# A change to a kernel

A Trainium2 kernel in Tile. Each change is traced through the code before it is run; then its result is given, and at the end why.

## The inputs

From the reference program:

~~~python
D_MODEL = 1024
BATCH = 1
SEQ = 256
DEPTH = 1
CONV_CH = D_MODEL // 2
CONV_K = 31
CONV_GROUPS = 8
POOL_CH = D_MODEL // 2
POOL_WINDOWS = (2, 4, 8, 16)
N_POOL_GROUPS = len(POOL_WINDOWS)
POOL_GROUP_CH = POOL_CH // N_POOL_GROUPS
POOL_GROUP_OUT = D_MODEL // N_POOL_GROUPS
N_BRANCH = 2
COL_A_VAL = CONV_CH
COL_A_GATE = 2 * CONV_CH
COL_POOL = 2 * CONV_CH + POOL_CH
COL_GATE_A = COL_POOL + D_MODEL
IN_COLS = COL_POOL + N_BRANCH * D_MODEL
D_FF = ((8 * D_MODEL // 3 + 127) // 128) * 128
FFN_K = 3
ALPHA = (2.0 * DEPTH) ** 0.25
BETA = (8.0 * DEPTH) ** -0.25
LN_EPS = 1e-5
N_MOD = 6
DEPTH_2 = 2
N_MIXERS = 3
GDN_DK = 128
GDN_DV = 128
GDN_HEADS = D_MODEL // GDN_DK
GDN_CONV = 4
GDN_CHUNK = 64
GDN_QK = GDN_HEADS * GDN_DK
GDN_V = GDN_HEADS * GDN_DV
GDN_IN = 2 * GDN_QK + 2 * GDN_V + 2 * GDN_HEADS
MOBA_DH = 128
MOBA_HEADS = D_MODEL // MOBA_DH
MOBA_BLOCK = 256
MOBA_TOPK = 3
MOBA_QBLOCK = 16
ROPE_THETA = 500000.0
ROPE_DIMS = MOBA_DH // 4
RET_DK = 256
def setup_inputs(seed=0):
    out = dict(first_inputs(seed))
    for name, value in second_inputs(seed + 1).items():
        if name != "x":
            out[name + "_2"] = value
    return out
def setup_inputs(seed=0):
    import zlib
    import numpy as np
    out = dict(_drawn_inputs(seed))
    spreads = {}
    factors = {'b_ada': 8.0,
     'b_dw_a': 8.0,
     'ln_a_g': 8.0,
     'ln_a_b': 49.013,
     'pool_scale': 8.0,
     'b_dw_f': 8.0,
     'a_norm_g_2': 22.712}
    for name, (base, spread) in spreads.items():
        noise = np.random.default_rng([zlib.crc32(name.encode()), seed]).standard_normal(out[name].shape)
        drawn = base * np.exp(spread * noise) if base else spread * noise
        out[name] = jnp.asarray(drawn.astype(out[name].dtype))
    for name, factor in factors.items():
        out[name] = (out[name] * factor).astype(out[name].dtype)
    return out
~~~

## The kernel

This version passes the check below. Parts that the changes do not touch are left out, as marked.

~~~python
from contextlib import ExitStack
import numpy as np
import concourse.bass as bass
import concourse.tile as tile
from concourse import mybir
from concourse._compat import with_exitstack
F32 = mybir.dt.float32
F32R = mybir.dt.float32r
AF = mybir.ActivationFunctionType
OP = mybir.AluOpType
PSUM = bass.MemoryType.PSUM
S = 256
D = 1024
KT = D // 128
CONV_K = 31
POOL_WINDOWS = (2, 4, 8, 16)
ALPHA = 2.0 ** 0.25
ALPHA2 = 4.0 ** 0.25
DFF = 2816
FT = DFF // 128
NH = 8
LN_EPS = 1e-5
NORM_EPS = 1e-6
BIG = 1e30
C_ID, C_U, C_US, C_NM, C_CS = 0, 128, 256, 384, 512
C_PW = C_CS + 512
C_W = C_PW + 3
C_BAND = C_W
C_ALL = C_BAND + 4 * 384
# ... lines 30 to 55 left out
    def __init__(self, parts, a, b, kind, axis=None, rows=128):
        self.parts, self.a, self.b, self.kind, self.rows = parts, a, b, kind, rows
        self.subs = [Sub(self, i, axis) for i in range(2 if axis else 1)]
        self.loaded = False
class Sub:
    def __init__(self, chunk, i, axis):
        self.chunk, self.i, self.axis = chunk, i, axis
        self.split = self.done = False
class Stream:
    def __init__(self, nc, ctx, tc, chunks, R, H, LA):
        self.nc, self.ch, self.R, self.H, self.LA = nc, chunks, R, H, LA
        self.raw_p = ctx.enter_context(tc.tile_pool(name="raw", bufs=R))
        self.hi_p = ctx.enter_context(tc.tile_pool(name="whi", bufs=H))
        self.lo_p = ctx.enter_context(tc.tile_pool(name="wlo", bufs=H))
        self.subs = [u for c in chunks for u in c.subs]
        self.ssub = [(i, u) for i, u in enumerate(self.subs) if u.chunk.kind == "s"]
        self.pos = self.nl = self.ns = 0
        self.hold_split = True
    def _load(self, c):
        c.raw = self.raw_p.tile([128, 2048], F32, tag="raw", name="raw")
        c.view = c.raw[:, 0:c.a * c.b].rearrange("p (a b) -> p a b", a=c.a)
        for sl, src in c.parts:
            self.nc.sync.dma_start(c.view if sl is None else c.view[:, :, sl], src)
        c.loaded = True
    def _split(self, u):
        c = u.chunk
        na, nb = c.a, c.b
        raw = c.view
# ... lines 84 to 89 left out
        hi = self.hi_p.tile([128, 1024], F32R, tag="whi", name="whi")
        lo = self.lo_p.tile([128, 1024], F32R, tag="wlo", name="wlo")
# ... lines 92 to 96 left out
    def pump(self):
        while True:
            go = False
            if self.nl < len(self.ch):
                j = self.nl - self.R
                if j < 0 or all(u.split or u.done for u in self.ch[j].subs):
                    self._load(self.ch[self.nl])
                    self.nl += 1
                    go = True
            if self.ns < len(self.ssub):
                i, u = self.ssub[self.ns]
                j = self.ns - self.H
                if u.chunk.loaded and i <= self.pos + self.LA and (j < 0 or self.ssub[j][1].done):
                    self._split(u)
                    self.ns += 1
                    go = True
            if not go:
                return
    def next(self):
        self.pump()
        u = self.subs[self.pos]
        assert u.chunk.loaded and (u.chunk.kind != "s" or u.split), (self.pos, u.chunk.kind)
        self.pos += 1
        return u
    def done(self, u):
        u.done = True
        self.pump()
class Side:
    def __init__(self):
        self.tasks = []
    def add(self, gen):
        self.tasks.append([gen, 1])
    def tick(self):
        for t in list(self.tasks):
            t[1] -= 1
            if t[1] <= 0:
                try:
                    t[1] = next(t[0]) or 1
                except StopIteration:
                    self.tasks.remove(t)
    def drain(self):
        while self.tasks:
            self.tick()
class HL:
    def __init__(self, pairs, per):
        self.pairs, self.per = pairs, per
    def _at(self, w, kt, n):
        t = self.pairs[kt // self.per][w]
        i = kt % self.per
        return t[:, i, :] if n == 1 else t[:, i:i + n, :]
    def h(self, kt, n=1):
        return self._at(0, kt, n)
    def l(self, kt, n=1):
        return self._at(1, kt, n)
@with_exitstack
def model_kernel(ctx, tc, a, R=3, H=6, LA=4):
    nc = tc.nc
    v_, s_, g_, t_ = nc.vector, nc.scalar, nc.gpsimd, nc.tensor
    ctx.enter_context(tc.manual_schedule())
    chunks = []
    def wsrc(w, r0, nk, c0, n):
        return w[r0:r0 + nk * 128, c0:c0 + n].rearrange("(k p) n -> p k n", p=128)
    def add(kind, w, r0, nk, c0, n, axis=None):
        chunks.append(Chunk([(None, wsrc(w, r0, nk, c0, n))], nk, n, kind, axis))
    def add_T(w, c0, kind="s"):
        add(kind, w, 0, KT, c0, 256, "n")
    def add_N(w, nchunk, kind="s"):
        for j in range(nchunk):
            add(kind, w, j * 256, 2, 0, D, "k")
    def add_N512(w, c0, c1):
        for kk in range(2):
            chunks.append(Chunk([(slice(0, 256), wsrc(w, kk * 512, 4, c0, 256)),
                                 (slice(256, 512), wsrc(w, kk * 512, 4, c1, 256))] if c1 != c0 + 256 else
                                [(None, wsrc(w, kk * 512, 4, c0, 512))], 4, 512, "s", "k"))
    w_ada, w_in = a["w_ada"][0], a["w_in"][0]
    def ffn_chunks(w13, w2):
        add_N512(w13, 0, DFF)
        for j in range(1, 11):
            add_T(w13, j * 256)
            add_T(w13, DFF + j * 256)
        add_N(w2, 11)
    for j in range(6, 14):
        add_T(w_in, j * 256, "f")
    for j in range(2):
        add("f", a["w_pw_a"][0], 0, 4, j * 512, 512, "n")
    chunks.append(Chunk([(None, a["w_pool"][0].rearrange("g p n -> p g n"))], 4, 256, "f", "k"))
    add_N(a["w_out"][0], 4, "f")
    ffn_chunks(a["w_up"][0], a["w_down"][0])
    aw = a["a_w_in_2"][0]
    add_N512(aw, 3 * D, 3 * D + 256)
    add("s", aw, 0, KT, 4096, 16)
    for j in range(4):
        add_T(aw, j * 256)
        add_T(aw, D + j * 256)
    for j in range(4):
        add_T(aw, 2 * D + j * 256)
    add_N512(aw, 3 * D + 512, 3 * D + 768)
    add_N(a["a_w_out_2"][0], 4)
    ffn_chunks(a["f_w13_2"][0], a["f_w2_2"][0])
    bq = a["b_w_qkv_2"][0]
    add_N512(bq, 2 * D, 2 * D + 256)
    for j in range(4):
        add_T(bq, j * 256)
        add_T(bq, D + j * 256)
    add_N512(bq, 2 * D + 512, 2 * D + 768)
    add_N(a["b_w_out_2"][0], 4)
    ffn_chunks(a["f_w13_2"][1], a["f_w2_2"][1])
    const = ctx.enter_context(tc.tile_pool(name="const", bufs=1))
    xp = ctx.enter_context(tc.tile_pool(name="xp", bufs=1))
    gbp = ctx.enter_context(tc.tile_pool(name="gbp", bufs=1))
    hhp = ctx.enter_context(tc.tile_pool(name="hhp", bufs=1))
    sm = ctx.enter_context(tc.tile_pool(name="sm", bufs=4))
    psA = ctx.enter_context(tc.tile_pool(name="psA", bufs=4, space=PSUM))
    psB = ctx.enter_context(tc.tile_pool(name="psB", bufs=4, space=PSUM))
    def bank_a(name="acc"):
        return psA.tile([128, 512], F32, tag="acc", name=name)
    def bank_b(name="pb"):
        return psB.tile([128, 512], F32, tag="pb", name=name)
    ct = const.tile([128, C_W], F32, name="ct")
    cT = const.tile([128, 8], F32, name="cT")
    x = xp.tile([128, 2, D], F32, name="x")
    ident = ct[:, C_ID:C_ID + 128]
    U = ct[:, C_U:C_U + 128]
    US = ct[:, C_US:C_US + 128]
    NM = ct[:, C_NM:C_NM + 128]
    mhalf = ct[:, C_PW:C_PW + 1]
    phalf = ct[:, C_PW + 1:C_PW + 2]
    pm16 = ct[:, C_PW + 2:C_PW + 3]
    ones = const.tile([128, 128], F32, name="ones")
    cols = const.tile([128, 3 * 128 + 96], F32, name="cols")
    modT = const.tile([128, 48], F32, name="modT")
    b_adaT = cols[:, 0:48]
    b_dwaT = cols[:, 48:52]
    lnagT = cols[:, 52:56]
    lnabT = cols[:, 56:60]
    pscT = cols[:, 60:68]
    b_dwfT = cols[:, 68:112]
    w_dwaT = cols[:, 128:252].rearrange("p (j c) -> p j c", c=4)
    aconvT = cols[:, 384:480].rearrange("p (j c) -> p j c", c=24)
    def wdwf_col(j, t):
        r = j * 44 + t
        return cols[:, 252 + r - 128:253 + r - 128] if r >= 128 else cols[:, 256 + r:257 + r]
    W = Stream(nc, ctx, tc, chunks, R, H, LA)
    side = Side()
    tick = side.tick
    GB = {}
    def load_gb(key, gsrc, bsrc):
        gt = gbp.tile([128, D], F32, tag="g", name="gt")
        bt = gbp.tile([128, D], F32, tag="b", name="bt")
        nc.sync.dma_start(gt, gsrc.partition_broadcast(128))
        nc.sync.dma_start(bt, bsrc.partition_broadcast(128))
        GB[key] = (gt, bt)
    ROW = {}
    def ada_fold(jobs):
        for k in range(KT):
            for acc, ts in jobs:
                w = ts[k // 4][:, k % 4, :]
                if k == 0:
                    v_.tensor_scalar(acc, w, cT[:, 0:1], None, op0=OP.mult)
                else:
                    v_.scalar_tensor_tensor(acc, w, cT[:, k:k + 1], acc, OP.mult, OP.add)
    def ada_cols(acc, n, t, plus):
        pb = bank_b("mod")
        for i in range(n):
            t_.matmul(pb[:, i:i + 1], acc[:, i * 128:(i + 1) * 128], ones[:, 0:1], start=True, stop=True)
        if plus:
            v_.scalar_tensor_tensor(modT[:, t:t + n], pb[:, 0:n], 1.0, b_adaT[:, t:t + n], OP.add, OP.add)
        else:
            v_.tensor_add(modT[:, t:t + n], pb[:, 0:n], b_adaT[:, t:t + n])
    def ada_row_start(m, pool):
        ROW[m] = pool.tile([128, D], F32, tag="row", name="row", bufs=1)
        nc.sync.dma_start(ROW[m], a["b_ada"][0][m * D:(m + 1) * D].partition_broadcast(128))
    def ada_row(acc, m, j):
        pb = bank_b("row")
        t_.matmul(pb[:, 0:256], ones, acc, start=True, stop=True)
        sl = slice(j * 256, (j + 1) * 256)
        v_.tensor_add(ROW[m][:, sl], pb[:, 0:256], ROW[m][:, sl])
    def rstd_of(mv):
        v_.tensor_scalar(mv[:, 2:3], mv[:, 1:2], LN_EPS, None, op0=OP.add)
        g_.tensor_tensor(mv[:, 3:4], mv[:, 2:3], mhalf, OP.pow)
        return mv[:, 0:1], mv[:, 3:4]
    def ln_stats(y):
        st = sm.tile([128, 2, 6], F32, tag="st", name="st")
        for b in range(2):
            v_.bn_stats(st[:, b, :], y[:, b * 512:(b + 1) * 512])
        mv = sm.tile([128, 4], F32, tag="mv", name="mv")
        v_.bn_aggr(mv[:, 0:2], st)
        return rstd_of(mv)
    def h_tiles():
        return HL([(hhp.tile([128, KT, 256], F32R, tag="hh", name="hh"),
                    hhp.tile([128, KT, 256], F32R, tag="hl", name="hl"))], KT)
    def hl_write(dh, dl, src):
        s_.activation(dh, src, AF.Copy)
        v_.tensor_sub(dl, src, dh.bitcast(F32))
    def to_T(src, half, out, mod=None, pool=None):
        ts = slice(half * 128, (half + 1) * 128)
        for b in range(2):
# ... lines 294 to 298 left out
            if mod is not None:
                sc, sh = mod
                full = pool.tile([128, 4, 128], F32, tag="full", name="full", bufs=1)
# ... lines 302 to 307 left out
    def mm_T(out, wh, wl, n0, X, nk):
        for k in range(nk):
            w1, w2 = wh[:, k, n0:n0 + 128], wl[:, k, n0:n0 + 128]
            t_.matmul(out, w1, X.h(k), start=(k == 0), stop=False)
            t_.matmul(out, w1, X.l(k), start=False, stop=False)
            t_.matmul(out, w2, X.h(k), start=False, stop=(k == nk - 1))
    def mm_Tf(out, w, n0, X, nk):
        for k in range(nk):
            t_.matmul(out, w[:, k, n0:n0 + 128], X[:, k, :], start=(k == 0), stop=(k == nk - 1))
    def pair_T(X, f32=False):
        pb = bank_b()
        for i in range(2):
            u = W.next()
            o = pb[:, i * 256:(i + 1) * 256]
            if f32:
                mm_Tf(o, u.chunk.view, i * 128, X, KT)
            else:
                mm_T(o, u.wh, u.wl, 0, X, KT)
            W.done(u)
            tick()
        return pb
    def mm_N(out, wh, wl, X, kt, half, first, last):
        ts = slice(half * 128, (half + 1) * 128)
        lh, ll = X.h(kt)[:, ts], X.l(kt)[:, ts]
        t_.matmul(out, lh, wh, start=first, stop=False)
        t_.matmul(out, lh, wl, start=False, stop=False)
        t_.matmul(out, ll, wh, start=False, stop=last)
    def stage_N(X, nk, tail, part1, part2, f32=False, before=None):
        acc = [[bank_a() for _ in range(2)] for _ in range(2)]
        def step(u, kt, half, b):
            sl = slice(b * 512, (b + 1) * 512)
            o = acc[half][b]
            if f32:
                t_.matmul(o, X[:, kt, half * 128:(half + 1) * 128], u.chunk.view[:, u.i, sl],
                          start=(kt == 0), stop=(kt == nk - 1))
            else:
                mm_N(o, u.wh[:, 0, sl], u.wl[:, 0, sl], X, kt, half, kt == 0, kt == nk - 1)
        for kt in range(nk - tail):
            if before and kt in before:
                before[kt]()
            u = W.next()
            for half in range(2):
                for b in range(2):
                    step(u, kt, half, b)
                if half == 0:
                    tick()
            W.done(u)
            tick()
        side.drain()
        held = [None] * tail
        for b in range(2):
            for i in range(tail):
                if b == 0:
                    held[i] = W.next()
                step(held[i], nk - tail + i, 0, b)
        part1(0, acc[0])
        for b in range(2):
            for i in range(tail):
                step(held[i], nk - tail + i, 1, b)
                if b == 1:
                    W.done(held[i])
        part2(0)
        part1(1, acc[1])
        return lambda: part2(1)
    def group_N512(X, mid, evict, mid2=None):
        us = []
        accs = [bank_a("n0"), bank_a("n1")]
        for half in range(2):
            for g in range(4):
                if half == 0:
                    us.append(W.next())
                u = us[g]
                for k in range(2):
                    kt = g * 2 + k
                    mm_N(accs[half], u.wh[:, k, :], u.wl[:, k, :], X, kt, half, kt == 0, kt == KT - 1)
                if half == 1:
                    W.done(u)
                if g == 1 or half == 1:
                    tick()
            if half == 0:
                evict(0, accs[0])
                if mid:
                    mid()
            else:
                evict(1, accs[1])
    def ln_affine(half, gb, mean, rstd):
        g, bt = GB[gb]
        xs = x[:, half, :]
        for b in range(2):
            sl = slice(b * 512, (b + 1) * 512)
            v_.scalar_tensor_tensor(xs[:, sl], xs[:, sl], mean, g[:, sl], OP.subtract, OP.mult)
        for b in range(2):
            sl = slice(b * 512, (b + 1) * 512)
            v_.scalar_tensor_tensor(xs[:, sl], xs[:, sl], rstd, bt[:, sl], OP.mult, OP.add)
    def res_part1(half, acc, gb, alpha, row=None, pool=None):
        xs = x[:, half, :]
        st = sm.tile([128, 2, 6], F32, tag="st", name="st")
        for b in range(2):
            sl = slice(b * 512, (b + 1) * 512)
            src = acc[b]
            if row is not None:
                src = pool.tile([128, 512], F32, tag="gm", name="gm", bufs=1)
                v_.tensor_mul(src, acc[b], row[:, sl])
            v_.scalar_tensor_tensor(xs[:, sl], xs[:, sl], alpha, src, OP.mult, OP.add)
            v_.bn_stats(st[:, b, :], xs[:, sl])
        mv = sm.tile([128, 4], F32, tag="mv", name="mv")
        v_.bn_aggr(mv[:, 0:2], st)
        mean, rstd = rstd_of(mv)
        ln_affine(half, gb, mean, rstd)
    with tc.tile_pool(name="blk1", bufs=1) as b1:
        with tc.tile_pool(name="pro", bufs=1) as pro:
            crow = pro.tile([8, 128], F32, name="crow")
            nc.sync.dma_start(crow, a["c"].rearrange("o (r p) -> (o r) p", p=128))
            nc.sync.dma_start(ct[:, C_ID:C_ID + 128], a["table"][:, C_ID:C_ID + 128])
            nc.sync.dma_start(ct[:, C_PW:C_W], a["table"][:, C_PW:C_W])
            for half in range(2):
                nc.sync.dma_start(x[:, half, :], a["x"][0, half * 128:(half + 1) * 128, :])
            rows = pro.tile([128, 3, 128], F32, name="rows")
            arow = pro.tile([96, 128], F32, name="arow")
            g_.memset(ones, 1.0)
            g_.memset(rows, 0.0)
            def put_rows(src, r0, n, at, col):
                nc.sync.dma_start(rows[at:at + n, col, :], src[r0:r0 + n])
            r2 = lambda ap: ap.rearrange("r (t p) -> (r t) p", p=128)
            wdwf = r2(a["w_dw_f"][0])
            badar = pro.tile([48, 128], F32, name="badar")
            nc.sync.dma_start(badar, r2(a["b_ada"]))
            adaK, winK = {}, {}
            def load_K(kt):
                t = W.raw_p.tile([128, 8, 256], F32, tag="raw", name="adak")
                for i, m in enumerate((1, 0)):
                    nc.sync.dma_start(t[:, :, i * 128:(i + 1) * 128], wsrc(w_ada, 0, KT, m * D + kt * 128, 128))
                w1 = W.hi_p.tile([128, 1024], F32, tag="whi", name="wk1")
                nc.sync.dma_start(w1, w_in[kt * 128:(kt + 1) * 128, 0:1024])
                w2 = W.lo_p.tile([128, 512], F32, tag="wlo", name="wk2")
                nc.sync.dma_start(w2, w_in[kt * 128:(kt + 1) * 128, 1024:1536])
                adaK[kt], winK[kt] = t, (w1, w2)
# ... lines 445 to 451 left out
            xnT = hhp.tile([128, KT, 256], F32, tag="hl", name="xnT")
            hF = hhp.tile([128, KT, 256], F32, tag="hh", name="hF")
            for half in range(2):
                mean, rstd = ln_stats(x[:, half, :])
                y = b1.tile([128, D], F32, tag="y", name="y", bufs=1)
# ... lines 457 to 466 left out
            def mod_a(kt):
                acc = b1.tile([128, 256], F32, tag="ada", name="acc", bufs=3)
                for k in range(KT):
                    for i in range(2):
                        o, w = acc[:, i * 128:(i + 1) * 128], adaK[kt][:, k, i * 128:(i + 1) * 128]
                        if k == 0:
                            v_.tensor_scalar(o, w, cT[:, 0:1], None, op0=OP.mult)
                        else:
                            v_.scalar_tensor_tensor(o, w, cT[:, k:k + 1], o, OP.mult, OP.add)
                return acc
            def mod_b(kt, acc):
                pb = bank_b("mod")
                for i in range(2):
                    t_.matmul(pb[:, i:i + 1], acc[:, i * 128:(i + 1) * 128], ones[:, 0:1], start=True, stop=True)
                v_.scalar_tensor_tensor(modT[:, 8 + kt:9 + kt], pb[:, 0:1], 1.0, b_adaT[:, 8 + kt:9 + kt], OP.add, OP.add)
                v_.tensor_add(modT[:, kt:kt + 1], pb[:, 1:2], b_adaT[:, kt:kt + 1])
                v_.tensor_scalar(hF[:, kt, :], xnT[:, kt, :], modT[:, 8 + kt:9 + kt], modT[:, kt:kt + 1], OP.mult, OP.add)
            mod_b(0, mod_a(0))
            for kt in range(KT):
# ... lines 486 to 493 left out
                for n, nt in enumerate(order):
                    if n == 4 and acc is not None:
                        mod_b(kt + 1, acc)
                    t_.matmul(kb[n // 2][:, (n % 2) * 256:(n % 2 + 1) * 256], w1[:, nt * 128:(nt + 1) * 128], hF[:, kt, :],
                              start=(kt == 0 and n % 2 == 0), stop=(kt == KT - 1), skip_group_check=True)
                if kt == 4:
# ... lines 500 to 509 left out
                    band = pro.tile([128, 4, 384], F32, name="band")
                    nc.sync.dma_start(band, a["table"][:, C_BAND:C_ALL].rearrange("p (g t) -> p g t", g=4))
            def p2(pb):
                return pb.rearrange("p (i t) -> p i t", i=2)
            va = pro.tile([128, 4, 30 + S], F32, tag="t1", name="va")
            uN = pro.tile([128, 2, 512], F32, tag="t2", name="uN")
            g_.memset(va[:, :, 0:30], 0.0)
            pr = bank_b()
            for i in range(3):
# ... lines 519 to 521 left out
            sg = pro.tile([128, 4, 256], F32, tag="cv", name="sg")
# ... lines 523 to 527 left out
            cv = pro.tile([128, 4, 256], F32, tag="cv2", name="cv")
            pf = pro.tile([128, 4, 256], F32, tag="t3", name="pf")
            sga = pro.tile([128, 8, 256], F32, name="sga")
            sgb = pro.tile([128, 8, 256], F32, name="sgb")
            sq = pro.tile([128, 4, 256], F32, name="sq")
            wm = pro.tile([128, 128], F32, name="wm")
            g_.memset(wm, 1.0 / 512)
            st = {}
            def pool_gen():
                for g in range(4):
                    if g % 2 == 0:
                        yield 1
                        pb = bank_b("band")
                    o = (g % 2) * 256
                    us = slice(g * 128, (g + 1) * 128)
                    t_.matmul(pb[:, o:o + 256], uN[:, 0, us], band[:, g, 0:256], start=True, stop=False)
                    t_.matmul(pb[:, o + 128:o + 256], uN[:, 1, us], band[:, g, 256:384], start=False, stop=True)
                    if g % 2 == 1:
                        s_.activation(pf[:, g - 1:g + 1, :], p2(pb), AF.Copy)
            def conv_gen():
# ... lines 548 to 568 left out
                rs = pro.tile([128, 256], F32, name="rs")
                v_.tensor_scalar(rs, pv[:, 0:256], LN_EPS, None, op0=OP.add)
                s_.activation(rs, rs, AF.Sqrt)
                rr = pro.tile([128, 256], F32, name="rr")
# ... lines 573 to 579 left out
            def ada_load(m, j):
                ts = []
                for i, (p, tag) in enumerate(((W.hi_p, "whi"), (W.lo_p, "wlo"))):
                    t = p.tile([128, 4, 256], F32, tag=tag, name="adat")
                    g_.dma_start(t, wsrc(w_ada, i * 512, 4, m * D + j * 256, 256))
                    ts.append(t)
                adat[m, j] = ts
            jobs = [(2, j) for j in range(4)] + [(4, j) for j in range(4)] + [(3, j) for j in range(4)]
            def ada_gen():
                for n in range(0, len(jobs), 2):
                    js = [(b1.tile([128, 256], F32, tag="ada", name="acc", bufs=3), adat.pop(jobs[n + i])) for i in range(2)]
# ... lines 591 to 610 left out
            mg = [pro.tile([128, 4, 256], F32, tag="t1", name="mg0"), pro.tile([128, 4, 256], F32, tag="cv", name="mg1")]
            for q in range(4):
# ... lines 613 to 616 left out
                W.done(u)
                tick()
                d = sga[:, 2 * q:2 * q + 2, :]
                v_.tensor_mul(d, d, p2(pb))
            for half in range(2):
# ... lines 622 to 634 left out
                W.done(u)
                tick()
            class MG:
                def __getitem__(self, i):
                    p, k, ts = i
                    return mg[k // 4][p, k % 4, ts]
            X = h_tiles()
            def up1(half, acc):
                res_part1(half, acc, "ln1", ALPHA, row=ROW[2], pool=b1)
                xs = x[:, half, :]
                mean, rstd = ln_stats(xs)
                y = b1.tile([128, D], F32, tag="y", name="y", bufs=1)
                v_.tensor_scalar(y, xs, mean, rstd, OP.subtract, OP.mult)
                st[half] = y
            mid = stage_N(MG(), 8, 4, up1, lambda half: to_T(st[half], half, X, (32, 24), b1), f32=True)
        def conv_ff(out, pb, t0):
            ps = [pb[:, i * 256:(i + 1) * 256] for i in range(2)]
            for i in range(2):
                s_.activation(out[:, i, :], ps[i], AF.Identity, scale=wdwf_col(2, t0 + i), bias=b_dwfT[:, t0 + i:t0 + i + 1])
            for sh in (1, 2):
                for i in range(2):
                    v_.scalar_tensor_tensor(out[:, i, sh:256], ps[i][:, 0:256 - sh], wdwf_col(2 - sh, t0 + i),
                                            out[:, i, sh:256], OP.mult, OP.add)
        with tc.tile_pool(name="ff", bufs=2) as ff, tc.tile_pool(name="fh", bufs=1) as fp:
            f = HL([(fp.tile([128, FT, 256], F32R, name="fh"), fp.tile([128, FT, 256], F32R, name="fl"))], FT)
            def gate_up(j, o0, o1):
                s_.activation(o1, o1, AF.Gelu_apprx_tanh)
                v_.tensor_mul(o0, o0, o1)
                hl_write(f.h(2 * j, 2), f.l(2 * j, 2), o0)
            def otile(part):
                return ff.tile([128, 2, 256], F32, tag=f"o{part}", name="o")
            nt = [None, None]
            def ev_up(half, acc):
                nt[half] = ff.tile([128, 512], F32, tag="nt", name="nt")
                s_.activation(nt[half], acc, AF.Copy)
# ... lines 670 to 683 left out
            def row_gen():
                ada_row_start(5, b1)
                ld = {}
                def load(i):
                    t = b1.tile([128, 4, 256], F32, tag="adx", name="adx", bufs=2)
                    g_.dma_start(t, wsrc(w_ada, (i % 2) * 512, 4, 5 * D + (i // 2) * 256, 256))
                    ld[i] = t
                load(0)
                load(1)
                yield 6
                for i in range(8):
                    if i % 2 == 0:
                        acc = b1.tile([128, 256], F32, tag="ada", name="acc", bufs=3)
# ... lines 697 to 724 left out
            X = h_tiles()
            mid = stage_N(f, FT, 4, lambda half, acc: res_part1(half, acc, "ln2", ALPHA, row=ROW[5], pool=b1),
                          lambda half: to_T(x[:, half, :], half, X))
    def ffn(X, mid, gb, last, gkey, gsrc):
        with tc.tile_pool(name="ff2", bufs=2) as ff, tc.tile_pool(name="fh2", bufs=1) as fp:
            f = HL([(fp.tile([128, FT, 256], F32R, name="fh"), fp.tile([128, FT, 256], F32R, name="fl"))], FT)
            nt = [None, None]
            def ev(half, acc):
                t = ff.tile([128, 256], F32, tag="nt", name="nt")
                s_.activation(t, acc[:, 0:256], AF.Silu)
                v_.tensor_mul(t, t, acc[:, 256:512])
                nt[half] = t
            def first():
                bk = bank_a("ut")
                for half in range(2):
                    for i in range(2):
                        c0 = i * 256 + half * 128
                        t_.transpose(bk[:, c0:c0 + 128], nt[half][:, i * 128:(i + 1) * 128], ident)
                    if half == 0:
                        yield 2
                hl_write(f.h(0, 2), f.l(0, 2), bk.rearrange("p (i t) -> p i t", i=2))
# ... lines 746 to 748 left out
            for j in range(1, 11):
                pb = pair_T(X)
                sg = ff.tile([128, 512], F32, tag="sg", name="sg")
# ... lines 752 to 756 left out
            def p1(half, acc):
                res_part1(half, acc, gb, ALPHA2)
                if last:
                    nc.sync.dma_start(a["out"][0, half * 128:(half + 1) * 128, :], x[:, half, :])
            mid = stage_N(f, FT, 4, p1, (lambda half: None) if last else (lambda half: to_T(x[:, half, :], half, out)))
        return out, mid
    def hv(pb):
        return pb.rearrange("p (h t) -> p h t", h=4)
    with tc.tile_pool(name="gd", bufs=1) as gd:
        dtb = gd.tile([128, 8], F32, name="dtb")
        nc.sync.dma_start(dtb, a["a_dt_bias_2"][0].partition_broadcast(128))
        nal = gd.tile([128, 8], F32, name="nal")
        nc.sync.dma_start(nal, a["a_a_log_2"][0].partition_broadcast(128))
        ngb = gd.tile([128, 128], F32, name="ngb")
        nc.sync.dma_start(ngb, a["a_norm_g_2"][0].partition_broadcast(128))
        zg = gd.tile([128, 2, 8, 128], F32, name="zg")
        def z_group(j, mid):
            def evict(half, p):
                z4 = zg[:, half, j * 4:j * 4 + 4, :]
                s_.activation(z4, hv(p), AF.Silu)
                g_.tensor_tensor(z4, z4, ngb[:, None, :].to_broadcast([128, 4, 128]), OP.mult)
            group_N512(X, mid, evict)
        z_group(0, mid)
        load_gb("l1a", a["ln1_g_2"][0], a["ln1_b_2"][0])
        def small(name):
            return gd.tile([128, 2, 8], F32, name=name)
# ... lines 783 to 785 left out
        gc = gd.tile([128, 24], F32, name="gc")
        ssb = gd.tile([128, 4, 8], F32, name="ssb")
        L0 = gd.tile([128, 8, 2, 256], F32, name="L0")
        L1 = gd.tile([128, 8, 2, 128], F32, name="L1")
        st = {}
        u = W.next()
        pba = bank_b("ba")
# ... lines 793 to 798 left out
        baT = gd.tile([16, 256], F32, name="baT")
        s_.activation(baT, pba[0:16, 0:256], AF.Copy)
        s_.activation(nal, nal, AF.Exp)
        def gates_gen():
# ... lines 803 to 805 left out
            ba = gd.tile([128, 2, 16], F32, name="ba")
# ... lines 807 to 830 left out
            for q in range(2):
                for half in range(2):
# ... lines 833 to 847 left out
                    s_.activation(d, d, AF.Exp)
                st["E", q] = True
        side.add(gates_gen())
        def conv4(tile0, out):
            pb = pair_T(X)
            ps = [pb[:, i * 256:(i + 1) * 256] for i in range(2)]
            for i in range(2):
                s_.activation(out[:, i, :], ps[i], AF.Copy, scale=aconvT[:, 3, tile0 + i:tile0 + i + 1])
            for sh in (1, 2, 3):
                for i in range(2):
                    t = tile0 + i
                    v_.scalar_tensor_tensor(out[:, i, sh:256], ps[i][:, 0:256 - sh], aconvT[:, 3 - sh, t:t + 1],
                                            out[:, i, sh:256], OP.mult, OP.add)
            s_.activation(out, out, AF.Silu)
        def pair_gen(j, qk):
            sqt = gd.tile([128, 2, 2, 256], F32, tag="sqt", name="sqt", bufs=1)
            for m in range(2):
                s_.activation(sqt[:, m], qk[:, m], AF.Square)
            while not st.get(("E", j // 2)):
                yield 1
            yield 2
            pss = bank_a("pss")
            for m in range(2):
                for half in range(2):
                    for i in range(2):
                        cc = m * 4 + half * 2 + i
                        t_.matmul(pss[:, cc:cc + 1], sqt[:, m, i, half * 128:(half + 1) * 128], ones[:, 0:1],
                                  start=True, stop=True)
            hs = slice(2 * j, 2 * j + 2)
            v_.tensor_scalar(ssb[:, j, :], pss[:, 0:8], NORM_EPS, None, op0=OP.add)
            s4 = ssb[:, j, :].rearrange("p (a h i) -> p a h i", a=2, h=2)
            rc = sm.tile([128, 2, 2], F32, tag="rc", name="rc")
            v_.reciprocal(rc, s4[:, 1])
            g_.tensor_tensor(rk[:, :, hs], s4[:, 1], phalf[:, None, :].to_broadcast([128, 2, 2]), OP.pow)
            v_.tensor_scalar(rq[:, :, hs], s4[:, 0], 128.0 * NORM_EPS, None, op0=OP.mult)
            v_.tensor_mul(rho[:, :, hs], rc, beta[:, :, hs])
            qT, kT = qk[:, 0], qk[:, 1]
            for i in range(2):
                h = 2 * j + i
                pb = bank_a("kk")
                p0 = pb.rearrange("p (a t) -> p a t", a=2)
                t_.matmul(p0[:, 0, :], kT[:, i, 0:128], kT[:, i, :], start=True, stop=True)
                t_.matmul(p0[:, 1, :], kT[:, i, 0:128], qT[:, i, :], start=True, stop=True)
                pb = bank_a("kk")
                p1 = pb[:, 0:256].rearrange("p (a t) -> p a t", a=2)
                t_.matmul(p1[:, 0, :], kT[:, i, 128:256], kT[:, i, 128:256], start=True, stop=True)
                t_.matmul(p1[:, 1, :], kT[:, i, 128:256], qT[:, i, 128:256], start=True, stop=True)
                for m in range(2):
                    v_.scalar_tensor_tensor(L0[:, h, m, :], p0[:, m, :], rho[:, 0, h:h + 1], L0[:, h, 1, :],
                                            OP.mult, OP.mult)
                    v_.scalar_tensor_tensor(L1[:, h, m, :], p1[:, m, :], rho[:, 1, h:h + 1], L1[:, h, 1, :],
                                            OP.mult, OP.mult)
                yield 1
            st["L", j] = True
        RW = 1056
        rr = [gd.tile([128, RW], F32, tag=f"rr{i}", name="rr") for i in range(3)]
        tmp = gd.tile([128, 128], F32, tag="junk", name="tmp", bufs=2)
        wv = gd.tile([128, 2, 8, 128], F32, name="wv")
        oh = gd.tile([128, KT, 256], F32R, name="oh")
        Tm = [gd.tile([128, 8, 128], F32, tag=f"tm{ck}", name="Tm") for ck in range(2)]
        Tt = [gd.tile([128, 8, 128], F32, tag=f"tt{ck}", name="Tt") for ck in range(2)]
        LM = [None] * 2
        Xs = [None] * 2
        for t in (*Tm, *Tt, *rr):
            g_.memset(t, 0.0)
        g_.memset(rr[2][:, 0:1024:33], 1.0)
        GB4 = [slice(32 * b, 32 * b + 32) for b in range(4)]
        def LT(ck, h):
            return L0[:, h, 0, 0:128] if ck == 0 else L1[:, h, 0, :]
        def LTs(ck):
            return L0[:, :, 0, 0:128] if ck == 0 else L1[:, :, 0, :]
        def base_gen():
            G, R, RT = rr
            def blk(t):
                return t[:, 0:1024].rearrange("p (i j) -> p i j", i=32)
            def sub(t):
                return t.rearrange("p (s r) -> p s r", s=2)[:, :, 0:512].rearrange("p s (i j) -> p s i j", i=16)
            def combo(t, p):
                return blk(t)[p].rearrange("p i c -> p c i")
            while not all(st.get(("L", j)) for j in range(4)):
                yield 1
            for p in GB4:
                for ck in range(2):
                    s_.activation(combo(G, p)[:, ck * 8:ck * 8 + 8, :], LTs(ck)[p, :, p], AF.Copy)
            lm = gd.tile([128, 8, 128], F32, tag="sqt", name="lm0")
            LM[0] = [lm[:, 0:4], lm[:, 4:8]]
            LM[1] = [gd.tile([128, 4, 128], F32, tag="og", name="lm1", bufs=2) for _ in range(2)]
            for t in (lm, *LM[1]):
                g_.memset(t, 0.0)
            v_.transpose(out=blk(R), in_=blk(G))
            RL, TL = sub(R), sub(RT)
            yield 1
            for j in range(15):
                n, w = 15 - j, j + 1
                li = RL[:, :, j + 1:16, j:j + 1].to_broadcast([128, 2, n, w])
                tj = TL[:, :, j:j + 1, 0:w].to_broadcast([128, 2, n, w])
                tv = tmp[:, 0:2 * n * w].rearrange("p (s n w) -> p s n w", s=2, w=w)
                v_.tensor_mul(tv, li, tj)
                v_.tensor_sub(TL[:, :, j + 1:16, 0:w], TL[:, :, j + 1:16, 0:w], tv)
                if j % 3 == 2:
                    yield 1
            s_.activation(blk(R), blk(RT).rearrange("p i j -> p j i"), AF.Copy)
            v_.transpose(out=blk(G), in_=blk(RT))
            v_.transpose(out=blk(RT), in_=blk(R))
            for b, p in enumerate(GB4):
                c0 = 32 * b
                for ck in range(2):
                    cc = slice(ck * 8, ck * 8 + 8)
                    for q in range(2):
                        s_.activation(LM[ck][q][p, :, c0 + 16:c0 + 32], LTs(ck)[p, 4 * q:4 * q + 4, c0 + 16:c0 + 32],
                                      AF.Copy, scale=pm16[p])
                    v_.tensor_copy(Tt[ck][p, :, p], combo(G, p)[:, cc, :])
                    s_.activation(Tm[ck][p, :, p], combo(RT, p)[:, cc, :], AF.Copy)
            st["T"] = True
        H4 = range(4)
        cs = [slice(i * 128, (i + 1) * 128) for i in H4]
        GR = [(ck, q) for q in range(2) for ck in range(2)]
        def mm4(lhs, rhs, pb=None):
            pb = bank_b("m4") if pb is None else pb
            for i in H4:
                t_.matmul(pb[:, cs[i]], lhs(i), rhs(i), start=True, stop=True)
            return pb
        def neg(dst, src):
            v_.tensor_scalar(dst, src, -1.0, None, op0=OP.mult)
        po = {}
        wt = {}
        og = {}
        oT = []
        def rms(q, half):
            p = po[q, half]
            for i in H4:
                junk = gd.tile([128, 128], F32, tag="junk", name="junk", bufs=2)
                s_.activation(junk, p[:, cs[i]], AF.Square, accum_out=mss[:, half, q * 4 + i:q * 4 + i + 1])
            m = mss[:, half, q * 4:q * 4 + 4]
            v_.scalar_tensor_tensor(m, m, 1.0 / 128, rq[:, half, q * 4:q * 4 + 4], OP.mult, OP.add)
            g_.tensor_tensor(m, m, mhalf.to_broadcast([128, 4]), OP.pow)
        def scale_o(q, half):
            o = gd.tile([128, 4, 128], F32, tag="og", name="og", bufs=2)
            for i in H4:
                h = q * 4 + i
                v_.scalar_tensor_tensor(o[:, i, :], po[q, half][:, cs[i]], mss[:, half, h:h + 1], zg[:, half, h, :],
                                        OP.mult, OP.mult)
            og[q, half] = o
        def put_o(q, half):
            pb = bank_b("ot")
            for i in H4:
                t_.transpose(pb[:, cs[i]], og[q, half][:, i, :], ident)
            ts = slice(half * 128, (half + 1) * 128)
            hl_write(oT[0].h(q * 4, 4)[:, :, ts], oT[0].l(q * 4, 4)[:, :, ts], hv(pb))
        def tail_gen():
            while not st.get("T"):
                yield 1
            yield 1
            X1 = [gd.tile([128, 8, 128], F32, tag=f"rr{ck}", name="X1") for ck in range(2)]
            for ck in range(2):
                Xs[ck] = gd.tile([128, 8, 128], F32, tag="qk", name="Xs", bufs=2)
                g_.memset(Xs[ck], 0.0)
            for ck, q in GR:
                hs = slice(q * 4, q * 4 + 4)
                pb = mm4(lambda i: LM[ck][q][:, i, :], lambda i: Tm[ck][:, q * 4 + i, :])
                v_.scalar_tensor_tensor(X1[ck][:, hs, :], hv(pb), -1.0, ident[:, None, :].to_broadcast([128, 4, 128]),
                                        OP.mult, OP.add)
                if ck:
                    yield 1
            for ck, q in GR:
                hs = slice(q * 4, q * 4 + 4)
                pb = mm4(lambda i: Tt[ck][:, q * 4 + i, :], lambda i: X1[ck][:, q * 4 + i, :])
                s_.activation(Tm[ck][:, hs, :], hv(pb), AF.Copy)
                pb = mm4(lambda i: X1[ck][:, q * 4 + i, :], lambda i: Tt[ck][:, q * 4 + i, :])
                s_.activation(Tt[ck][:, hs, :], hv(pb), AF.Copy)
                if ck:
                    yield 1
            for ck, q in GR:
                hs = slice(q * 4, q * 4 + 4)
                pb = mm4(lambda i: LT(ck, q * 4 + i), lambda i: Tm[ck][:, q * 4 + i, :])
                for o in (0, 64):
                    s_.activation(Xs[ck][o + 32:o + 64, hs, o:o + 32], hv(pb)[o + 32:o + 64, :, o:o + 32], AF.Copy)
                if ck:
                    yield 1
            for ck, q in GR:
                hs = slice(q * 4, q * 4 + 4)
                pb = mm4(lambda i: Tt[ck][:, q * 4 + i, :], lambda i: Xs[ck][:, q * 4 + i, :])
                for o in (0, 64):
                    neg(Tm[ck][o + 32:o + 64, hs, o:o + 32], hv(pb)[o + 32:o + 64, :, o:o + 32])
                pb = mm4(lambda i: Xs[ck][:, q * 4 + i, :], lambda i: Tt[ck][:, q * 4 + i, :])
                for o in (0, 64):
                    neg(Tt[ck][o:o + 32, hs, o + 32:o + 64], hv(pb)[o:o + 32, :, o + 32:o + 64])
                if ck:
                    yield 1
            for ck, q in GR:
                hs = slice(q * 4, q * 4 + 4)
                pb = bank_b("m4")
                for i in H4:
                    t_.matmul(pb[:, i * 128:i * 128 + 64], LT(ck, q * 4 + i)[0:64, :], Tm[ck][0:64, q * 4 + i, 0:64],
                              start=True, stop=True)
                s_.activation(Xs[ck][64:128, hs, 0:64], hv(pb)[64:128, :, 0:64], AF.Copy)
                if ck:
                    yield 1
            for ck, q in GR:
                hs = slice(q * 4, q * 4 + 4)
                pb = bank_b("m4")
                for i in H4:
                    t_.matmul(pb[0:64, i * 128:i * 128 + 64], Xs[ck][64:128, q * 4 + i, 0:64],
                              Tt[ck][64:128, q * 4 + i, 64:128], start=True, stop=True)
                neg(Tt[ck][0:64, hs, 64:128], hv(pb)[0:64, :, 0:64])
                if ck:
                    yield 1
            oT.append(HL([(oh[:, 4 * i:4 * i + 4], gd.tile([128, 4, 256], F32R, tag=f"rr{i}", name="ol")) for i in range(2)], 4))
            wt[0] = gd.tile([128, 8, 128], F32, tag="tm0", name="w0")
            wt[1] = gd.tile([128, 8, 128], F32, tag="tm1", name="w1")
            for q in range(2):
                hs = slice(q * 4, q * 4 + 4)
                pb = mm4(lambda i: Tt[0][:, q * 4 + i, :], lambda i: wv[:, 0, q * 4 + i, :])
                s_.activation(wt[0][:, hs, :], hv(pb), AF.Copy)
            yield 1
            for q in range(2):
                hs = slice(q * 4, q * 4 + 4)
                pb = mm4(lambda i: L0[:, q * 4 + i, 0, 128:256], lambda i: wt[0][:, q * 4 + i, :])
                v_.tensor_sub(wv[:, 1, hs, :], wv[:, 1, hs, :], hv(pb))
                po[q, 0] = mm4(lambda i: L0[:, q * 4 + i, 1, 0:128], lambda i: wt[0][:, q * 4 + i, :], bank_a("o0"))
                rms(q, 0)
            yield 1
            for q in range(2):
                hs = slice(q * 4, q * 4 + 4)
                pb = mm4(lambda i: Tt[1][:, q * 4 + i, :], lambda i: wv[:, 1, q * 4 + i, :])
                s_.activation(wt[1][:, hs, :], hv(pb), AF.Copy)
                scale_o(q, 0)
            yield 1
            for q in range(2):
                pb = bank_a("o1")
                for i in H4:
                    h = q * 4 + i
                    t_.matmul(pb[:, cs[i]], L0[:, h, 1, 128:256], wt[0][:, h, :], start=True, stop=False)
                    t_.matmul(pb[:, cs[i]], L1[:, h, 1, :], wt[1][:, h, :], start=False, stop=True)
                po[q, 1] = pb
                rms(q, 1)
                put_o(q, 0)
            yield 1
            for q in range(2):
                scale_o(q, 1)
            yield 1
            for q in range(2):
                put_o(q, 1)
                st["o", q] = True
        for j in range(4):
            qk = gd.tile([128, 2, 2, 256], F32, tag="qk", name="qk", bufs=2)
            conv4(2 * j, qk[:, 0])
            conv4(8 + 2 * j, qk[:, 1])
            side.add(pair_gen(j, qk))
        side.add(base_gen())
        side.add(tail_gen())
        def v_gen(j, vT):
            yield 2
            pb = bank_a("vtp")
            for i in range(2):
                for half in range(2):
                    cc = (i * 2 + half) * 128
                    t_.transpose(pb[:, cc:cc + 128], vT[:, i, half * 128:(half + 1) * 128], ident)
            for i in range(2):
                for half in range(2):
                    h = 2 * j + i
                    cc = (i * 2 + half) * 128
                    s_.activation(wv[:, half, h, :], pb[:, cc:cc + 128], AF.Copy, scale=rk[:, half, h:h + 1])
        for j in range(4):
            vT = gd.tile([128, 2, 256], F32, tag="qk", name="vT", bufs=2)
            conv4(16 + 2 * j, vT)
            side.add(v_gen(j, vT))
        z_group(1, None)
        X = h_tiles()
        def need(q):
            while not st.get(("o", q)):
                tick()
        need(0)
        mid = stage_N(oT[0], 8, 4, lambda half, acc: res_part1(half, acc, "l1a", ALPHA2),
                      lambda half: to_T(x[:, half, :], half, X), before={4: lambda: need(1)})
    X, mid = ffn(X, mid, "l2a", False, None, (a["ln2_g_2"][0], a["ln2_b_2"][0]))
    with tc.tile_pool(name="mo", bufs=1) as mo:
        vN = mo.tile([128, 2, 8, 128], F32, name="vN")
        def v_group(j, mid):
            group_N512(X, mid, lambda half, p: s_.activation(vN[:, half, j * 4:j * 4 + 4, :], hv(p), AF.Copy))
        v_group(0, mid)
        load_gb("l1b", a["ln1_g_2"][1], a["ln1_b_2"][1])
        oT = HL([(mo.tile([128, KT, 256], F32R, name="oh"), mo.tile([128, KT, 256], F32R, name="ol"))], KT)
        msk = mo.tile([128, 3, 128], F32, name="msk")
        g_.memset(msk[:, 1, :], 0.0)
        pm = bank_b()
        t_.transpose(pm[:, 0:128], NM, ident)
        v_.tensor_copy(msk[:, 0, :], pm[:, 0:128])
        v_.tensor_copy(msk[:, 2, :], pm[:, 0:128])
        swap = [(i + 16) % 32 for i in range(32)]
        scale = 128.0 ** -0.5
        cs_b = ct[0:32, None, C_CS:C_CS + 256].to_broadcast([32, 2, 256])
        sn_b = ct[0:32, None, C_CS + 256:C_CS + 512].to_broadcast([32, 2, 256])
        st = {"v": 1}
        def rope(out):
            pb = pair_T(X)
            p3 = pb.rearrange("p (i t) -> p i t", i=2)
            s_.activation(out, p3, AF.Copy)
            t1 = mo.tile([32, 2, 256], F32, tag="t1", name="t1", bufs=2)
            v_.stream_shuffle(t1.rearrange("p i t -> p (i t)"), out[0:32].rearrange("p i t -> p (i t)"), swap)
            v_.tensor_mul(t1, t1, sn_b)
            v_.tensor_mul(out[0:32], p3[0:32], cs_b)
            v_.tensor_add(out[0:32], out[0:32], t1)
        def head_gen(h, qT, kT):
            yield 1
            pb = bank_b("sc")
            t_.matmul(pb[:, 0:128], qT[:, 0:128], kT[:, 0:128], start=True, stop=True)
            t_.matmul(pb[:, 128:384], qT[:, 128:256], kT, start=True, stop=True)
            p3 = pb[:, 0:384].rearrange("p (b t) -> p b t", b=3)
            sc = mo.tile([128, 3, 128], F32, tag="sc", name="sc", bufs=4)
            v_.tensor_add(sc, p3, msk)
            mx = sm.tile([128, 8], F32, tag="mx", name="mx")
            v_.tensor_reduce(mx[:, 0:3], sc, mybir.AxisListType.X, OP.max)
            v_.tensor_tensor(mx[:, 1:2], mx[:, 1:2], mx[:, 2:3], OP.max)
            v_.tensor_scalar(mx[:, 4:6], mx[:, 0:2], -scale, None, op0=OP.mult)
            s_.activation(sc[:, 0, :], sc[:, 0, :], AF.Exp, scale=scale, bias=mx[:, 4:5], accum_out=mx[:, 6:7])
            s_.activation(sc[:, 1:3, :], sc[:, 1:3, :], AF.Exp, scale=scale, bias=mx[:, 5:6], accum_out=mx[:, 7:8])
            rc = sm.tile([128, 2], F32, tag="rc2", name="rc2")
            v_.reciprocal(rc, mx[:, 6:8])
            v_.tensor_scalar(sc[:, 0, :], sc[:, 0, :], rc[:, 0:1], None, op0=OP.mult)
            v_.tensor_scalar(sc[:, 1:3, :], sc[:, 1:3, :], rc[:, 1:2], None, op0=OP.mult)
# ... lines 1169 to 1172 left out
            pT = mo.tile([128, 384], F32, tag="pT", name="pT", bufs=4)
            s_.activation(pT, pt[:, 0:384], AF.Copy)
            yield 1
            while st["v"] <= h // 4:
                yield 1
            po = bank_b("po")
            t_.matmul(po[:, 0:256], vN[:, 0, h, :], pT[:, 0:256], start=True, stop=False)
            t_.matmul(po[:, 128:256], vN[:, 1, h, :], pT[:, 256:384], start=False, stop=True)
            hl_write(oT.h(h), oT.l(h), po[:, 0:256])
            st["o", h] = True
        for j in range(4):
            qT = mo.tile([128, 2, 256], F32, tag="qT", name="qT", bufs=2)
            kT = mo.tile([128, 2, 256], F32, tag="kT", name="kT", bufs=2)
# ... lines 1186 to 1189 left out
        v_group(1, None)
        st["v"] = 2
        X = h_tiles()
        def need_h(h):
            while not st.get(("o", h)):
                tick()
        mid = stage_N(oT, 8, 4, lambda half, acc: res_part1(half, acc, "l1b", ALPHA2),
                      lambda half: to_T(x[:, half, :], half, X), before={k: (lambda k=k: need_h(k)) for k in range(4)})
    ffn(X, mid, "l2b", True, None, (a["ln2_g_2"][1], a["ln2_b_2"][1]))
_INS = ['x', 'c', 'w_ada', 'b_ada', 'w_in', 'w_dw_a', 'b_dw_a', 'ln_a_g', 'ln_a_b', 'w_pw_a',
# ... lines 1200 to 1202 left out
_OUT = ((1, 256, 1024), 'float32')
def kernel(**inputs):
# ... lines 1205 to 1209 left out
    for name in _INS:
        arr = np.ascontiguousarray(inputs[name])
        arrays[f"in_{name}_dram"] = arr
        aps[name] = nc.dram_tensor(f"in_{name}_dram", arr.shape, mybir.dt.from_np(arr.dtype), kind="ExternalInput").ap()
    arrays["in_table_dram"] = const_table()
    aps["table"] = nc.dram_tensor("in_table_dram", (128, C_ALL), F32, kind="ExternalInput").ap()
    aps["out"] = nc.dram_tensor("out_0_dram", _OUT[0], F32, kind="ExternalOutput").ap()
# ... lines 1217 to 1221 left out
~~~

## The check

Each version is built for the chip and then run in the instruction-level simulator with its race detector on. The run must end, and the outputs must be finite and agree with the reference within bounds. A version can fail by a data race, a semaphore race, a deadlock, NaN or inf, wrong values, a read of memory that it has not written, or a refusal by the build. The simulator fills memory that was never written with NaN and refuses most reads of bytes that still belong to an earlier tile. Tile gives a tile its slot at its first write; tiles of one tag take their slots in the order in which the code first writes them, while other ready work may be reordered; a deadlock over slots is found when the kernel is built.

## Change 1, to the kernel above

~~~diff
--- before.py
+++ after.py
@@ -188,9 +188,9 @@
     for j in range(4):
         add_T(aw, j * 256)
         add_T(aw, D + j * 256)
+    add_N512(aw, 3 * D + 512, 3 * D + 768)
     for j in range(4):
         add_T(aw, 2 * D + j * 256)
-    add_N512(aw, 3 * D + 512, 3 * D + 768)
     add_N(a["a_w_out_2"][0], 4)
     ffn_chunks(a["f_w13_2"][0], a["f_w2_2"][0])
     bq = a["b_w_qkv_2"][0]
@@ -382,8 +382,7 @@
                     mm_N(accs[half], u.wh[:, k, :], u.wl[:, k, :], X, kt, half, kt == 0, kt == KT - 1)
                 if half == 1:
                     W.done(u)
-                if g == 1 or half == 1:
-                    tick()
+                tick()
             if half == 0:
                 evict(0, accs[0])
                 if mid:
@@ -999,9 +998,6 @@
                 yield 1
             yield 1
             X1 = [gd.tile([128, 8, 128], F32, tag=f"rr{ck}", name="X1") for ck in range(2)]
-            for ck in range(2):
-                Xs[ck] = gd.tile([128, 8, 128], F32, tag="qk", name="Xs", bufs=2)
-                g_.memset(Xs[ck], 0.0)
             for ck, q in GR:
                 hs = slice(q * 4, q * 4 + 4)
                 pb = mm4(lambda i: LM[ck][q][:, i, :], lambda i: Tm[ck][:, q * 4 + i, :])
@@ -1009,6 +1005,9 @@
                                         OP.mult, OP.add)
                 if ck:
                     yield 1
+            for ck in range(2):
+                Xs[ck] = gd.tile([128, 8, 128], F32, tag=("rr2", "sqt")[ck], name="Xs")
+                g_.memset(Xs[ck], 0.0)
             for ck, q in GR:
                 hs = slice(q * 4, q * 4 + 4)
                 pb = mm4(lambda i: Tt[ck][:, q * 4 + i, :], lambda i: X1[ck][:, q * 4 + i, :])
@@ -1053,6 +1052,8 @@
                 if ck:
                     yield 1
             oT.append(HL([(oh[:, 4 * i:4 * i + 4], gd.tile([128, 4, 256], F32R, tag=f"rr{i}", name="ol")) for i in range(2)], 4))
+            while not all(st.get(("v", j)) for j in range(4)):
+                yield 1
             wt[0] = gd.tile([128, 8, 128], F32, tag="tm0", name="w0")
             wt[1] = gd.tile([128, 8, 128], F32, tag="tm1", name="w1")
             for q in range(2):
@@ -1096,8 +1097,9 @@
             side.add(pair_gen(j, qk))
         side.add(base_gen())
         side.add(tail_gen())
+        z_group(1, None)
         def v_gen(j, vT):
-            yield 2
+            yield 4
             pb = bank_a("vtp")
             for i in range(2):
                 for half in range(2):
@@ -1108,11 +1110,11 @@
                     h = 2 * j + i
                     cc = (i * 2 + half) * 128
                     s_.activation(wv[:, half, h, :], pb[:, cc:cc + 128], AF.Copy, scale=rk[:, half, h:h + 1])
+            st["v", j] = True
         for j in range(4):
             vT = gd.tile([128, 2, 256], F32, tag="qk", name="vT", bufs=2)
             conv4(16 + 2 * j, vT)
             side.add(v_gen(j, vT))
-        z_group(1, None)
         X = h_tiles()
         def need(q):
             while not st.get(("o", q)):
~~~

### Trace

1. Hunks in diff order.
 - Chunk list: the `3*D+512` `add_N512` moves ahead of four `add_T(aw, 2*D+...)`.
 - `group_N512`: `tick()` after every g, so 8 ticks per group instead of 5.
 - `tail_gen`: `Xs` leaves tag `qk` (bufs=2) for tags `rr2` and `sqt`, and is allocated after the X1 loop.
 - `tail_gen`: a wait on `st["v", j]` before `wt`.
 - `z_group(1)` moves before the v loop.
 - `v_gen`: `yield 2` becomes `yield 4`, and `st["v", j]` is set at its end.

2. Does the weight order match its consumers? Two k-axis chunks give four subs, which `z_group(1)` takes with four `W.next()`; then eight subs feed four `pair_T`. Held subs number 4 of H=6, so two further splits fit. The order agrees.

3. Are the new `Xs` homes free and large enough? `rr2` held RT at 1056 floats; `Xs[0]` needs 1024. RT's last reads, the transpose and `combo(RT, p)`, precede `st["T"] = True`. `sqt` held `lm`, 1024 floats, read only by `LM[ck][q]` in the X1 loop, which now precedes the allocation. `X1` uses `rr0` and `rr1`, and `ol` later takes those. Both tags have one buffer, and `g_.memset` fully writes each SBUF tile. Closed by the moved position.

4. Is `wv` written before `wt[0]` reads it? The new while loop emits nothing further until all four `v_gen` bodies are emitted. `rk` comes from `pair_gen`, emitted long before. Closed, provided that every `v_gen` gets its ticks, which `need(0)` supplies.

5. Ticks, counted from the add of `pair_gen(3)`. With `E` already set, tick 1 returns 2, tick 3 emits pss and head 0, tick 4 head 1, and tick 5 sets `("L",3)`. The pace of `gates_gen` is partly hidden, but `E` for q=1 is needed earlier by `pair_gen(2)`. `base_gen` starts at 5, its column loop takes 6 to 10, and T is set at 11. `tail_gen` yields at 11, runs X1 at 12 and 13, and its second GR loop at 14 (q=0) and 15 (q=1).
 `z_group(1)` uses ticks 1–8, so the convs give vT0 9–10, vT1 11–12, vT2 13–14, vT3 15–16.

6. When is vT0 read, relative to vT2's first write? Both `qk` slots hold vT0 and vT1. `v_gen(0)` is added after tick 10; tick 11 returns 4, ticks 12, 13, 14 leave 3, 2, 1, and tick 15 runs its body. vT2's first write, `s_.activation(out[:, i, :], ps[i], AF.Copy, ...)`, is issued right after tick 14. With the old `yield 2` the body ran on the first tick of conv vT2, before that write. So a third tile now asks for one of two slots while vT0's transposes are still later in the code.

7. Could the later transposes still release the slot? They are on PE while the blocked write is on ScalarE. PE must first pass vT3's first 24 matmuls, then tick 15, where `tail_gen` stands ahead of `v_gen(0)` in the task list. That trip issues four `mm4` (ck 0 and 1, two each), every one in a `psB` bank drained by `s_.activation(..., hv(pb), AF.Copy)`.
 `psB` has 4 banks: vT2's `pb` is undrained, vT3's is half filled, leaving 2. The third `mm4` needs a drain which stands behind vT2's blocked activation; the Trainium skill's PSUM page gives ScalarE's queue as strict FIFO. PE starts and completes matmuls in program order, so the transposes stay behind that `mm4`. The ring is: ScalarE needs vT0's slot, which needs PE's transposes, which need a `pb` bank, which needs ScalarE.

8. Could reordering break the ring? Hoisting the transposes would, since `vtp` is on another tag. The kernel enters `tc.manual_schedule()`, which points to code order, though its exact freedom is not printed.

9. Are more ticks inside `group_N512` harmful to `psA`? n0 holds one bank; kk banks drain on VectorE independently of n0, and `o0` and `o1` now come after the v wait. No ring there when free banks are handed out.

10. Weighing: values and reads hold under the new flags and tags. The fault met first is the `qk` slot wanted by vT2 before vT0's readers are issued, closed into a cycle by the `psB` banks. The forecast is a slot deadlock, with the remaining doubt on scheduling freedom.

Verdict before the run: it deadlocks (chance of passing: 20 in 100).

### Result

The version deadlocked.

~~~text
DeadlockException: Deadlock detected!
Tile raw_4675 (needed by I-4676, InstDMACopy from kernel.py::78) is waiting for a slot of tag 'raw' (without tag= or offset=, a tile's tag is its name) of pool 'raw' (bufs=3); all of that tag's slots are held by raw_4367, raw_4448, raw_4566.
Tile vT_4536 (needed by I-4636, InstActivation from kernel.py::854) is waiting for a slot of tag 'qk' of pool 'gd' (bufs=2); all of that tag's slots are held by vT_4337, vT_4418.
Tile m4_4690 (needed by I-4691, InstMatmult from kernel.py::967) is waiting for a slot of tag 'pb' of pool 'psB' (bufs=4); all of that tag's slots are held by m4_4678, m4_4684, pb_4537, pb_4646.
If the tiles on a line above must be live at the same time, raise bufs= for their tag or give some of them another tag.
  line 1219, in kernel: with _tile.TileContext(nc) as tc:
~~~

## Trying a fix

Steps 6 and 7 found this fault: vT_4536 is vT2, vT_4337 and vT_4418 are vT0 and vT1, and m4_4690 is the third `mm4` lacking a psB bank; raw_4675 is a follower. `v_gen` must run within four ticks of its add, so `yield 4` becomes `yield 3`.

~~~diff
--- before.py
+++ after.py
@@ -1100,5 +1100,5 @@
         z_group(1, None)
         def v_gen(j, vT):
-            yield 4
+            yield 3
             pb = bank_a("vtp")
             for i in range(2):
~~~

`v_gen(0)`, added after tick 10, now runs its body at tick 14, directly before vT2's first write; `v_gen(1)` does so at tick 16, before vT3's. The `mm4` drains of tick 14 also precede the blocked activation, so both rings open. There is no spare tick, and a fault in the new `Xs` homes or the later `wt` wait could still have been hidden, but their reads and writes stand in order. Passing is likely. Chance of passing: 86 in 100.

The patched version passed the check.

The run confirms that a body at the fourth tick after its add passes; the patched version was not run on a chip. The patch cures the fault for the check by issuing the reads earlier, adds no other order, and keeps one of the two ticks that the change added. "both rings open" is false: the printed lines show one ring, through `qk` and `pb`. No run tested the moved `Xs` or the `wt` wait alone.

## Why change 1 failed

With bufs=2, where the first tile is released before the second, the third tile of a tag waits for the release of the first, so the first tile's last reads have to be issued before the third tile's first write wherever in-order queues tie them together. The slot rule comes from the message; the issue order comes from the code. Before the change, `yield 2` placed these reads at the third tick after the add, one tick inside the limit.

On a chip. The build stops while the instructions are being ordered, so no program exists and nothing reaches a chip.

The trace in hindsight. The forecast was right, by the true cause. Steps 6 and 7 decided it and hold. Step 8's doubt is settled as far as this run goes: the build did not move the transposes ahead of the blocked matmul. Step 5 rests in part on the partly hidden pace of `gates_gen`; the message confirms only that `m4` matmuls stood there. Step 9 agrees with the message, which lists no wait for `acc`. The `raw` wait, which the trace did not name, is a further entry in the same report. It was gone when only the `yield` changed, but the readers that hold those slots stand in left-out lines of `_split`, so that it follows from the ring is inferred. The patched version passed with the new weight order, the new `Xs` tags and the wait before `wt` all in place.

To carry over. When a delay in a side generator changes, count ticks to see whether its reads of a bufs=2 tile are issued before the third tile's first write, and which PSUM banks are held by then.
